# A change to a kernel

A Trainium2 kernel in raw Bass. Each change is traced through the code before it is run; then its result is given, and at the end why.

## The inputs

From the reference program:

~~~python
D_MODEL = 1024
BATCH = 1
SEQ = 512
DEPTH = 1
GRID_W = 64
CTX_LEN = 256
D_MIX = D_MODEL
ML_HEADS = 4
ML_HEAD_DIM = 128
ML_WIDTH = ML_HEADS * ML_HEAD_DIM
HG_HEADS = 4
HG_HEAD_DIM = 128
HG_WIDTH = HG_HEADS * HG_HEAD_DIM
ML_COLS = 4 * ML_WIDTH + 4 * ML_HEADS
HG_COLS = 5 * HG_WIDTH
IN_COLS = ML_COLS + HG_COLS
CONV_W = 3
D_FF = 2816
ML_CHUNK = 64
HG_CHUNK = 32
N_MOD = 6
EPS = 1e-6
F32 = jnp.float32
DEPTH_2 = 2
SB_HEADS = 4
SB_HEAD_DIM = 64
Q_BLOCK = 128
RET_HEADS = 4
RET_QK_DIM = 64
RET_V_DIM = 128
RET_CHUNK = 128
ROPE_BASE = 10000.0
POOL_GROUPS = 4
POOL_GROUP_DIM = 64
POOL_WINDOWS = (2, 4, 8, 16)
N_BRANCHES = 3
SB_W = SB_HEADS * SB_HEAD_DIM
RET_QK_W = RET_HEADS * RET_QK_DIM
RET_V_W = RET_HEADS * RET_V_DIM
POOL_W = POOL_GROUPS * POOL_GROUP_DIM
SPLITS = (SB_W, SB_W, SB_W, RET_QK_W, RET_QK_W, RET_V_W, RET_V_W, POOL_W, N_BRANCHES * D_MODEL)
D_IN = SB_W * 3 + RET_QK_W * 2 + RET_V_W * 2 + POOL_W + N_BRANCHES * D_MODEL
def setup_inputs(seed=0):
    out = dict(first_inputs(seed))
    for name, value in second_inputs(seed + 1).items():
        if name != "x":
            out[name + "_2"] = value
    return out
def setup_inputs(seed=0):
    import zlib
    import numpy as np
    out = dict(_drawn_inputs(seed))
    spreads = {}
    factors = {'mlstm_norm_w': 3.033,
     'hgrn_lb_logits': 8.0,
     'g_ffn1_2': 4.332,
     'pool_scale_2': 23.045,
     'g_ffn2_2': 38.364,
     'g_final_2': 22.72,
     'g_mix_2': 4.499}
    for name, (base, spread) in spreads.items():
        noise = np.random.default_rng([zlib.crc32(name.encode()), seed]).standard_normal(out[name].shape)
        drawn = base * np.exp(spread * noise) if base else spread * noise
        out[name] = __import__('jax').numpy.asarray(drawn.astype(out[name].dtype))
    for name, factor in factors.items():
        out[name] = (out[name] * factor).astype(out[name].dtype)
    return out
~~~

## The kernel

This version passes the check below. Parts that the changes do not touch are left out, as marked.

~~~python
from contextlib import ExitStack
import concourse.bass as bass
import numpy as np
from concourse import mybir
F32 = mybir.dt.float32
F32R = mybir.dt.float32r
U8 = mybir.dt.uint8
ALU = mybir.AluOpType
ACT = mybir.ActivationFunctionType
P = 128
D = 1024
KD = D // P
T = 512
# ... lines 14 to 17 left out
SLAB = 256
SB_HEADS, SB_DIM = 4, 64
RET_HEADS, RET_DIM = 4, 64
# ... lines 21 to 25 left out
PAD = 16
LIVE = [T - P * j for j in range(TT)]
LIVE_AT = [sum(LIVE[:j]) for j in range(TT)]
LIVE_ALL = sum(LIVE)
CT = 256
CTT = CT // P
TA = T + CT
TAT = TA // P
GRID = (T // 64, 64)
ML_HEADS, HG_HEADS = 4, 4
# ... lines 36 to 39 left out
N_MOD = 6
MOD_TILES = N_MOD * KD
MOD_W = 2 * D
# ... lines 43 to 49 stand in the diff
        ("mk", ML_W + SLAB), ("mv", 2 * ML_W + SLAB), ("mo", 3 * ML_W + SLAB)]
       + [(n, HG_AT + o + e) for n, o in (("hq", 0), ("zf", ML_W), ("zb", 2 * ML_W), ("hv", 3 * ML_W), ("hg", 4 * ML_W)) for e in (0, SLAB)])
MV_AT, GATE_AT, MO_AT, CONV_SLABS = (1, 8), 2, (5, 9), (0, 4, 6, 7)
IN1_SLABS = len(IN1)
OUT1_SLABS = D // SLAB
COL_AT, n_col = {}, 0
for name_, width_ in (("g_ffn1", 16), ("g_mix", 16), ("g_ffn2", 16), ("g_final", 8), ("pool_scale", 4), ("norm1", 8), ("norm2", 8),
# ... lines 57 to 61 left out
HG_N = 2 * HG_HEADS
HG_STEPS = 6 * 2 * HG_HEADS + HG_HEADS
MOD_AT = (2, 5, 6, 8, 10, 11, 12, 16, 17, 18, 19, 22, 24, 25, 26)
# ... lines 65 to 70 stand in the diff
uses_, ctx_uses_ = [0, 1], [0, 0]
for i_, (name_, _) in enumerate(IN1):
    p_ = (0, 1, 0, 0, 1, 0, 1, 0, 1, 0)[i_] if i_ < 10 else i_ % 2
# ... lines 74 to 98 left out
LATC = (slice(CT, TA), slice(0, T))
CTXC = (slice(0, CT), slice(T, TA))
# ... lines 101 to 142 left out
def build(nc, io):
    with ExitStack() as ctx:
        base = [(nc.sbuf_base + 63) // 64 * 64]
        def place(name, shape, dt, at=None):
            size = int(np.prod(shape[1:])) * (1 if dt == U8 else 4)
            if at is None:
                at = base[0]
                base[0] = (at + size + 63) // 64 * 64
            return nc.alloc_sbuf_tensor_at(name, shape, dt, offset=at)
        def sem(name):
            return ctx.enter_context(nc.semaphore(name))
        x = place("x", [P, KD, T], F32)
        hh = place("hh", [P, KD, T], F32R)
        hl = place("hl", [P, KD, T], F32R)
        raw_at = base[0]
        raw = [place(f"raw{b}", [P, 8, SLAB], F32) for b in range(2)]
        whi = [place(f"whi{b}", [P, 8, SLAB], F32R) for b in range(2)]
# ... lines 160 to 166 stand in the diff
        sum1 = place("sum1", [P, KD // 2, P], F32, arena + 16 * TILE)
        sum3 = place("sum3", [P, KD // 2, P], F32, arena + 17 * TILE)
        snap71 = place("snap71", [P, T], F32, arena + 18 * TILE)
        snap5 = place("snap5", [P, HALF_T], F32, arena + 19 * TILE)
        snapq = place("snapq", [P, HALF_T], F32, arena + 19 * TILE + TILE // 2)
        hid = place("hid", [P, KF, T], F32, arena + KF * TILE)
        tdiff = place("tdiff", [P, 4, KD // 2, HALF_T], F32, arena + (KF + 6) * TILE)
        ygain = place("ygain", [P, KD, T], F32, arena + (KF + 14) * TILE)
# ... lines 175 to 177 left out
        sq = [place(f"sq{b}", [P, T], F32, scratch + b * TILE) for b in range(2)]
        std = place("std", [P, T], F32, scratch + 2 * TILE)
        rstd = place("rstd", [P, T], F32, scratch + 3 * TILE)
        ident = place("ident", [P, P], F32)
# ... lines 182 to 189 left out
        silc = place("silc", [P, KD, 32], F32)
        modc = place("modc", [P, MOD_TILES, 2], F32)
        wsc = place("wsc", [P, 3, KD], F32)
# ... lines 193 to 204 left out
        ch = tile_at("ch", [P, KD, CT], 0, F32R)
        cl = tile_at("cl", [P, KD, CT], 4, F32R)
        cx = tile_at("cx", [P, KD, CT], 8)
        xn = tile_at("xn", [P, KD, T], 0)
        modrow = [place("modrow0", [P, MOD_W // 4], F32, raw_at - 4 * TILE), place("modrow1", [P, MOD_W // 4], F32, int(raw_at - 2.75 * TILE))]
# ... lines 210 to 213 left out
        GI = [tile_at(f"gi{d}", [32 * d + 4, TA], 28.0625 + 1.5 * d)[32 * d:32 * d + 4] for d in range(2)]
        GF = [tile_at(f"gf{d}", [32 * d + 4, TA], 31.0625 + 1.5 * d)[32 * d:32 * d + 4] for d in range(2)]
# ... lines 216 to 279 left out
        sp_ = tile_at("sp", [P, LIVE_ALL], 27)
# ... lines 281 to 315 left out
        pm = [ctx.enter_context(nc.psum_tensor(f"pm{b}", [P, 2, T], F32)) for b in range(2)]
        pa = [ctx.enter_context(nc.psum_tensor(f"pa{b}", [P, T], F32)) for b in range(4)]
        raw_loaded = [sem("raw_loaded0"), sem("raw_loaded1")]
# ... lines 319 to 321 left out
        pm_free = [sem("pm_free0"), sem("pm_free1")]
        sq_done, sq_added, sq_summed, std_done, rstd_done = sem("sq_done"), sem("sq_added"), sem("sq_summed"), sem("std_done"), sem("rstd_done")
        hn_done, hh_done, hl_done = sem("hn_done"), sem("hh_done"), sem("hl_done")
# ... lines 325 to 327 left out
        x_act, x_dve = sem("x_act"), sem("x_dve")
        const_loaded, const_made = sem("const_loaded"), sem("const_made")
# ... lines 330 to 337 stand in the diff
        gates_copied, gact, gstep, gtr, gcol_done = (
            sem("gates_copied"), sem("gact"), sem("gstep"), sem("gtr"), sem("gcol_done"))
# ... lines 340 to 374 left out
        def cols(name, at, n=1):
            return col[:, COL_AT[name] + at:COL_AT[name] + at + n]
        def mod_col(part, k, ctx_=0):
            return modc[:, KD * part + k, ctx_:ctx_ + 1]
# ... lines 379 to 400 left out
        def ret_scores(p, j):
            if j == 2:
                return pm[0][:, p, 0:LIVE[2]]
            bank = pa[2 * p + (j > 0)]
# ... lines 405 to 407 left out
        def conv_channels(c):
            name, at = IN1[CONV_SLABS[c]]
            return at // P
        def mod_turned_to(n):
            tiles = slice(MOD_TILES1 * n, MOD_TILES1 * n + MOD_TILES1)
            bias = cols("b_mod", MOD_TILES1 * n, MOD_TILES1).rearrange("p (g t o) -> p t g o", g=4, o=1).to_broadcast([P, 4, 4, 2])
            return modc[:, tiles, :].rearrange("p (g t) j -> p t g j", g=4), bias
        def mod_columns(bank):
            return bank[:, 0:2 * MOD_TILES1].rearrange("p (t g j) -> p t g j", t=4, j=2)
# ... lines 417 to 435 left out
        def level_keys(h, m):
            half = 2 ** m
            return by_halves(hkeys[:], TA * h, HG_HEADS * TA + half, T // (2 * half), half)
        def level_queries(h, m, c):
            half = 2 ** m
# ... lines 441 to 491 left out
        def slab_view(w, l, c0):
            return w[l].rearrange("(k p) n -> p k n", p=P)[:, :, c0:c0 + SLAB] if isinstance(c0, int) else \
                w[l].rearrange("(k p) n -> p k n", p=P)[:, :, bass.ds(c0, SLAB)]
        block = ctx.enter_context(nc.Block())
        @block.sync
        def _(sp):
            def down_loads(s1, w):
                with sp.Fori(0, KD // 2) as j:
                    for b in range(2):
                        for i in range(2):
                            sp.wait_ge(split_done, s1 + 2 * b + i - 1 + 4 * j)
                            sp.sem_inc(stick, 1)
                            sp.dma_start(raw[i][:].rearrange("p k n -> p (k n)")[:, 0:DOWN_K * P].rearrange("p (k n) -> p k n", n=P),
                                         w[b][:, :, bass.ds(2 * P * j + P * i, P)]).then_inc(raw_loaded[i], 16)
# ... lines 506 to 521 stand in the diff
                if i >= 2:
                    sp.wait_ge(split_done, 2 + i - 1)
                if name == "gate":
                    sp.dma_start(raw[i % 2][:].rearrange("p k n -> p (k n)")[:, 0:KD // 2 * P], io["w_gate"][c0]).then_inc(raw_loaded[i % 2], 16)
                else:
                    sp.dma_start(raw[i % 2][:], slab_view(io["w_in"], 0, c0)).then_inc(raw_loaded[i % 2], 16)
            for i in range(KD, MOD_LOADS):
# ... lines 529 to 532 left out
                else:
                    sp.wait_ge(mod_used, i - 2)
                b = mod_buffer(i)
                sp.dma_start(modbuf[b], wm[i % KD][:, MOD_W * (i // KD):MOD_W * (i // KD) + MOD_W]).then_inc(mod_loaded[b], 16)
                if i == 2 * KD - 1:
                    sp.wait_ge(mod_used, KD + 1)
                    sp.dma_start(raw[0][:], slab_view(io["w_out"], 0, 0)).then_inc(raw_loaded[0], 16)
            for i in range(1, OUT1_SLABS):
                if i == 1:
                    sp.wait_ge(mod_used, MOD_LOADS - 2)
                else:
                    sp.wait_ge(split_done, OUT1_AT + i - 1)
                sp.dma_start(raw[i % 2][:], slab_view(io["w_out"], 0, SLAB * i)).then_inc(raw_loaded[i % 2], 16)
# ... lines 546 to 567 left out
            def mix(l):
# ... lines 569 to 584 left out
                with sp.Fori(0, 2) as j:
                    for b in range(2):
                        sp.wait_ge(split_done, s0 + 26 + b - 1 + 2 * j)
                        sp.sem_inc(stick, 1)
                        sp.dma_start(raw[b][:], slab_view(io["w_out_2"], l, SLAB * (2 * j + b))).then_inc(raw_loaded[b], 16)
# ... lines 590 to 594 left out
            for k0, k1, scaled in ((0, 4, (2, 1)), (4, 6, (3, 2)), (6, 8, (5, 2))):
                for e in range(2):
                    sp.wait_ge(out_copied[e], scaled[e])
                if k0 == 0:
                    sp.wait_ge(out_copied[2], 1)
                sp.dma_start(ov[:, :, P * k0:P * k1], oy[:, :, P * k0:P * k1]).then_inc(out_stored, 16)
# ... lines 601 to 608 left out
            return n
        @block.gpsimd
        def _(pool):
            nc.gpsimd.memset(ones[:], 1.0).then_inc(const_made, 1)
            nc.gpsimd.memset(eps[:], EPS).then_inc(const_made, 1)
            nc.gpsimd.memset(silc[:], 0.0).then_inc(const_made, 1)
            nc.gpsimd.memset(zrow[:], 0.0).then_inc(const_made, 1)
            pool.sem_inc(split_done, 2)
            pool.sem_inc(slab_used, 2)
            def split(idx, b, loaded, n=8 * SLAB):
                pool.wait_ge(raw_loaded[b], 16 * loaded)
                pool.wait_ge(slab_used, idx - 1)
                pool.sem_inc(tick, 1)
                r, h, o = (a[b][:].rearrange("p k n -> p (k n)")[:, 0:n] for a in (raw, whi, wlo))
# ... lines 623 to 628 left out
            def seven_split(b, loaded, g):
                pool.wait_ge(raw_loaded[b], 16 * loaded)
# ... lines 631 to 639 left out
                for o, src, c in ((W_A11, weight_part(b, 0, 0), ACT_A11), (W_S1, sum1[:], ACT_S1), (W_A12, weight_part(b, 0, 1), ACT_A12), (W_A22, weight_part(b, 1, 1), ACT_A22)):
                    pool.wait_ge(st_act, event(N_ACT, g, c))
                    pool.sem_inc(tick, 1)
                    nc.gpsimd.tensor_tensor(operand(wlo, o), src, operand(whi, o).bitcast(F32), ALU.subtract).then_inc(st_pool, 1)
# ... lines 644 to 672 left out
            def mix(l):
# ... lines 674 to 680 left out
                    split(s0 + 12 + 4 * j, 0, n0 + 2 + 2 * j)
                    split(s0 + 13 + 4 * j, 1, n1 + 4 + 4 * j)
                with pool.Fori(0, 2) as j:
# ... lines 684 to 691 stand in the diff
                pool.wait_ge(first_split, 2 * len(FIRST_PIECES))
                pool.sem_inc(hi_done, 1)
                pool.sem_inc(split_done, 1)
            for i, (name, _) in enumerate(IN1):
# ... lines 696 to 698 left out
                if i == 1:
                    pool.wait_ge(mod_used, KD)
                    nc.gpsimd.memset(mv[:, :, :, HEAD_DIM:], 1.0).then_inc(mv_ones, 1)
                split(2 + i, i % 2, i // 2 + 1, KD // 2 * P if name == "gate" else 8 * SLAB)
            def split_parts(idx, b, loaded):
                pool.wait_ge(raw_loaded[b], 16 * loaded)
# ... lines 705 to 718 left out
            def factor(h, m):
# ... lines 720 to 726 left out
                to = factors(h, m) if m < LEVELS else lend[:, :, h, :]
                nc.gpsimd.tensor_tensor(to, two[:, :, :, 0], two[:, :, :, 1], ALU.mult).then_inc(hd_made, 1)
            def keys(n):
                h, m = hg_level(n)
                half = 2 ** m
# ... lines 732 to 769 left out
            def hidden_low(q, j):
                pool.wait_ge(hidden_done, 2 + 2 * j)
                pool.sem_inc(tick, 1)
                at = slice(2 * j, 2 * j + 2) if isinstance(j, int) else bass.ds(2 * j, 2)
# ... lines 774 to 802 left out
        def act_squares(act, n, src, W):
            for k in range(KD):
                if 8 * n + k >= 2:
                    act.wait_ge(sq_added, 8 * n + k - 1)
                nc.scalar.activation(sq[k % 2][:, 0:W], src[:, k, :], ACT.Square).then_inc(sq_done, 1)
        def act_high(k, gain):
            at = bass.ds(k, 1)
            nc.scalar.activation(hh[:, at, :], x[:, at, :], ACT.Copy, scale=col[:, bass.ds(gain + k, 1)]).then_inc(hh_done, 1)
# ... lines 811 to 820 left out
        def act_root(act, n, W=T, rstd=rstd):
            nc.scalar.preload_act_table_set("natural_log_exp_and_others")
            act.wait_ge(sq_summed, n + 1)
            nc.scalar.activation(rstd[:, 0:W], pa[0][:, 0:W], ACT.Ln, bias=eps[:], scale=1.0 / D).then_inc(std_done, 1)
            act.wait_ge(std_done, n + 1)
            nc.scalar.activation(rstd[:, 0:W], rstd[:, 0:W], ACT.Exp, scale=-0.5).then_inc(rstd_done, 1)
        @block.scalar
# ... lines 828 to 834 stand in the diff
                act.wait_ge(ho_ready, h + 1)
                nc.scalar.activation(head_sq(h), bank, ACT.Square).then_inc(t_sq, 1)
            def head_root(h, bank):
                act.wait_ge(t_ss, h + 1)
                nc.scalar.activation(head_sq(h), bank, ACT.Ln, bias=eps[:], scale=1.0 / HEAD_DIM).then_inc(t_std, 1)
                act.wait_ge(t_std, 2 * h + 1)
                nc.scalar.activation(bank, head_sq(h), ACT.Exp, scale=-0.5).then_inc(t_std, 1)
            def head_high(h):
                act.wait_ge(t_step, h + 1)
# ... lines 844 to 874 stand in the diff
                    nc.scalar.activation(lat, pm[p][:].rearrange("p a (b c) -> p (a b) c", b=2), ACT.Copy).then_inc(pm_free[p], 1)
                    nc.scalar.activation(ctx_, pa[p][:].rearrange("p (b c) -> p b c", b=2), ACT.Copy).then_inc(ctx_free[p], 1)
                def values(i, e):
# ... lines 878 to 880 left out
                    nc.scalar.activation(mv[:, 0:TT, hs, 0:HEAD_DIM], pm[p][:].rearrange("p a (b h c) -> p (a b) h c", b=2, h=2), ACT.Copy).then_inc(
                        pm_free[p], 1)
                    nc.scalar.activation(mv[:, TT:TAT, hs, 0:HEAD_DIM], pa[p][:].rearrange("p (b h c) -> p b h c", b=2, h=2), ACT.Copy).then_inc(
                        ctx_free[p], 1)
                def centre(c):
# ... lines 886 to 890 left out
                    for t, ctx_ in ((0, False), (0, True), (1, True), (1, False)) if is_k else ((0, False), (1, False)):
                        src, dst = (pa[p][:, CT * t:CT * t + CT], cacc[t][:, T:TA]) if ctx_ else (pm[p][:, t, :], cacc[t][:, 0:T])
                        nc.scalar.activation(dst, src, ACT.Copy, scale=cols("ml_conv", 8 * 4 + conv_channels(c) + t)).then_inc(ml_centre, 1)
                def conv_out(c):
                    i = CONV_SLABS[c]
                    dst, w = (mk, TA) if IN1[i][0] == "mk" else (mq, T)
                    act.wait_ge(conv_step, CONV_AT[c + 1])
                    for t in range(2):
                        nc.scalar.activation(dst[:, conv_channels(c) % 4 + t, :], cacc[t][:, 0:w], ACT.Silu).then_inc(conv_silu, 1)
# ... lines 900 to 909 left out
                for g in range(4):
                    d, rows = g // 2, slice(32 * g, 32 * g + 4)
                    dst = (GI, GF)[g % 2][d]
# ... lines 913 to 930 left out
                for d in range(2):
                    act.wait_ge(gtr, d + 1)
                    turned, ends = pa[2 + d][:, 0:TAT * ML_HEADS], pa[2 + d][:, TAT * ML_HEADS:(TAT + TT) * ML_HEADS]
# ... lines 934 to 969 left out
                def scaled(h):
# ... lines 971 to 1024 left out
                for i in range(10, IN1_SLABS):
# ... lines 1026 to 1035 left out
                    elif name in ("hq", "hg"):
                        dst = hq if name == "hq" else hg
# ... lines 1038 to 1049 left out
                def blocks(n):
# ... lines 1051 to 1054 left out
                    for g in range(P // w):
                        rows, c = slice(w * g, w * g + w), slice(w * (g ^ 1), w * (g ^ 1) + w)
# ... lines 1057 to 1423 left out
        def dve_square(v, n, i, done, start=False, W=T):
# ... lines 1425 to 1436 left out
        def dve_down(v, n, s1, add, low=None):
# ... lines 1438 to 1457 left out
        def _(v):
# ... lines 1459 to 1596 left out
            def hgrn():
# ... lines 1598 to 1600 left out
                for d in range(2):
                    for e in range(2):
# ... lines 1603 to 1606 left out
                        for h in (2 * e, 2 * e + 1):
# ... lines 1608 to 1610 left out
                            for c in range(CTT):
                                at = T + P * c
                                to, f = (ctmp[:, P * c:P * c + P - 1][:, ::-1], hf[0][:, h, at + 1:at + P][:, ::-1]) if d == 0 else (
# ... lines 1614 to 1619 left out
                            at = P if d == 0 else P - 1
# ... lines 1621 to 1653 left out
                def queries(n):
                    h, m = hg_level(n)
                    half = 2 ** m
# ... lines 1657 to 1664 left out
                def states(n):
                    h, d = n // 2, n % 2
                    _, b, _, fifth = hg_set(n)
                    to = st[h % 2][d]
# ... lines 1669 to 1683 left out
                def mod_rest(r):
                    v.wait_ge(mod_turned, r + 2)
                    to, bias = mod_turned_to(r + 1)
# ... lines 1687 to 1711 left out
                nc.vector.scalar_tensor_tensor(wsc[:, 2, :], modc[:, KD * 4:KD * 5, 0], 1.0, cols("norm2", 0, KD), ALU.add, ALU.mult).then_inc(mod_added, 1)
# ... lines 1713 to 1723 left out
                head_norm(3, out_bank1(3))
                hgrn_low(3)
# ... lines 1726 to 1732 stand in the diff
                        if k:
                            v.wait_ge(sq_added, m)
# ... lines 1735 to 1758 stand in the diff
                                v.wait_ge(hl_done, KD * n + k - 1)
# ... lines 1760 to 1768 stand in the diff
                for i in range(OUT1_SLABS):
                    p = i % 2
                    for t in range(2):
# ... lines 1772 to 1778 left out
                        if k == KD - 1:
                            for e, done in ((0, x_mixed), (1, pm_free[p])):
                                part = slice(T // 2 * e, T // 2 * e + T // 2)
                                nc.vector.scalar_tensor_tensor(x[:, k, part], pm[p][:, t, part], mod_col(2, k), x[:, k, part], ALU.mult, ALU.add).then_inc(done, 1)
                            continue
                        nc.vector.scalar_tensor_tensor(x[:, k, :], pm[p][:, t, :], mod_col(2, k), x[:, k, :], ALU.mult, ALU.add).then_inc(
# ... lines 1785 to 1812 left out
                def up_conv(q, j):
                    for b in range(2):
                        c0 = CONV1 + 16 * b + 32 * j
                        for e, tap in enumerate(t_ for t_ in range(9) if t_ != 4):
                            for i in range(2):
                                src, at = tap_views(image(up_bank(q, b, i)), tap)
                                dst = image(gated[q][b][:, i, :])[:, at[0], at[1]]
# ... lines 1820 to 1859 left out
            def ffn(l, f):
# ... lines 1861 to 1865 left out
                def half(k, t):
# ... lines 1867 to 1887 left out
                def product(j):
                    v.wait_ge(pm_free[1], u0 + 1 + j)
                    v.wait_ge(usilu_done, q + 1 + j)
                    at = slice(2 * j, 2 * j + 2) if isinstance(j, int) else bass.ds(2 * j, 2)
# ... lines 1892 to 2017 left out
            def mix(l):
# ... lines 2019 to 2045 left out
                def rotate(i, parts=(0, 1)):
                    dst = (q_r, k_r)[i]
# ... lines 2048 to 2058 left out
                lo, hi = slice(0, 64), slice(64, 128)
                W = PAD + T
# ... lines 2061 to 2146 left out
                def decayed(h):
                    m, p = RET_HEADS * l + h, h % 2
                    for n_, j in enumerate(RET_ORDER):
# ... lines 2150 to 2152 left out
                        done = nc.vector.tensor_tensor(aret[p][:, LIVE_AT[j]:LIVE_AT[j] + LIVE[j]], ret_scores(p, j), decay[:, h, 0:LIVE[j]], ALU.mult)
# ... lines 2154 to 2193 left out
                BRANCH_FIRST = [r[0] + 2, r[1] + 3]
                def merge(j):
                    p, done = (0, BRANCH_FIRST) if isinstance(j, int) and j == 0 else (1, [r[0] + 3 + 3 * j, r[1] + 2 + 3 * j])
# ... lines 2197 to 2241 left out
                v.sem_inc(hn_done, KD)
# ... lines 2243 to 2247 left out
            nc.tensor.matmul(out, wh, ah, start=start, stop=False)
            nc.tensor.matmul(out, wh, al, start=False, stop=False)
            return nc.tensor.matmul(out, wl, ah, start=False, stop=stop)
        @block.tensor
        def _(pe):
            pe.wait_ge(const_loaded, 16 * 2)
            pe.wait_ge(const_made, 4)
            def norm(n, W=T):
                if n:
                    pe.wait_ge(std_done, n)
                pe.wait_ge(sq_added, 8 * n + KD)
                nc.tensor.matmul(pa[0][:, 0:W], ones[:], std[:, 0:W], start=True, stop=True).then_inc(sq_summed, 1)
            def two_norms():
                pe.wait_ge(sq_added, 8 * NORMS1 + KD)
                nc.tensor.matmul(pa[1][:], epsm[:], std[:], start=True, stop=False)
                nc.tensor.matmul(pa[1][:], ones[:], std2[:], start=False, stop=True).then_inc(sq_summed, 1)
                nc.tensor.matmul(pa[0][:], ones[:], std[:], start=True, stop=True).then_inc(sq_summed, 1)
            def slab_first(b, use, nh, slab):
                pe.wait_ge(hi_done, slab - 1)
                for k in range(KD):
                    pe.wait_ge(hl_done, 8 * nh + k + 1)
                    for i in range(2):
                        for src in (hh, hl):
                            nc.tensor.matmul(pm[use][:, i, :], whi[b][:, k, P * i:P * i + P], src[:, k, :], start=k == 0 and src is hh, stop=False)
                pe.wait_ge(split_done, slab + 1)
                for i in range(2):
# ... lines 2274 to 2281 stand in the diff
                    for i in range(2):
                        nc.tensor.matmul(pm[0][:, i, :], whi[0][:, k, P * i:P * i + P], hh[:, k, :], start=k == 0, stop=False)
                    pe.wait_ge(first_split, 2 * piece + 2)
                    for i in range(2):
                        nc.tensor.matmul(pm[0][:, i, :], wlo[0][:, k, P * i:P * i + P], hh[:, k, :], start=False, stop=False)
                    pe.wait_ge(hl_done, k + 1)
                    for i in range(2):
                        last = nc.tensor.matmul(pm[0][:, i, :], whi[0][:, k, P * i:P * i + P], hl[:, k, :], start=False, stop=k == KD - 1)
                return last
# ... lines 2291 to 2315 left out
            def turned(k):
# ... lines 2317 to 2464 left out
            def in1(i, between=None):
# ... lines 2466 to 2480 left out
                elif name in ("mv", "hv"):
# ... lines 2482 to 2486 left out
                        between()
                    pe.wait_ge(hl_done, 2 * KD)
# ... lines 2489 to 2495 stand in the diff
                        last = slab_t(b, hh, hl, p, KD, between)
                    if name in ("mk", "zf", "zb"):
                        pe.wait_ge(hl_done, 2 * KD)
                        last = context_t(b, p, between)
                last.then_inc(slab_used, 1)
            def modulation(first_, end):
# ... lines 2502 to 2519 stand in the diff
                    last = nc.tensor.matmul(bank[:, 8 * t:8 * t + 8].rearrange("p (g j) -> p g j", g=4), row[:, P * t:P * t + P], which, start=True, stop=True)
                last.then_inc(mod_turned, 1)
            def head_sum(h, bank):
                pe.wait_ge(t_sq, h + 1)
                nc.tensor.matmul(bank, ones[:], head_sq(h), start=True, stop=True).then_inc(t_ss, 1)
            def mlstm():
                def gate_columns(part):
# ... lines 2527 to 2529 left out
                    for d in range(2):
                        rows = slice(32 * d, 32 * d + 4)
                        pe.wait_ge(gstep, 6 * d + 6)
                        for t in range(TAT):
                            at = LATC[d].start + P * t if t < TT else CTXC[d].start + P * (t - TT)
# ... lines 2535 to 2542 left out
                def scores(s):
# ... lines 2544 to 2546 left out
                    at = T + P * i if i < 2 else P * (i - 2)
# ... lines 2548 to 2555 left out
                def turned(h):
# ... lines 2557 to 2742 left out
            def first():
                def idle(n):
                    for _ in range(n):
                        nc.tensor.matmul(pm[0][:, 0, 0:P], ident[:], ident[:], start=True, stop=True)
                def square_sum(n, acc, w):
                    pe.wait_ge(sq_added, KD * n + KD)
# ... lines 2749 to 2763 stand in the diff
                for i in range(11, IN1_SLABS):
                    in1(i)
                hgrn()
# ... lines 2767 to 2843 left out
            def mix(l):
# ... lines 2845 to 2864 left out
                for h in range(SB_HEADS):
# ... lines 2866 to 2871 left out
                    for j in range(TT):
                        k, q, rows = (k_sw, q_sw, op) if j in (1, 2) else (k_sb, q_sb, hp)
# ... lines 2874 to 2993 left out
    half = RET_DIM // 2
# ... lines 2995 to 3003 left out
    for at in (0, 32):
# ... lines 3005 to 3020 left out
    for at in range(0, P, 32):
        gate[:, at:at + ML_HEADS] = g["mlstm_gate_b"][0].reshape(4, ML_HEADS)
    rows = [g["g_ffn1_2"], g["g_mix_2"], g["g_ffn2_2"], g["g_final_2"], g["pool_scale_2"], g["norm1_w"], g["norm2_w"], g["final_norm_w"],
            np.stack([g["c"][0].reshape(KD, P), g["c_ctx"].reshape(KD, P)], 1), g["mlstm_norm_w"], g["hgrn_norm_w"], g["hgrn_lb_logits"],
            g["b_mod"], g["mlstm_conv_w"], g["ffn_conv_w"], gate]
# ... lines 3026 to 3030 left out
    arrays, io = {}, {}
# ... lines 3032 to 3040 left out
        io[name] = nc.dram_tensor("in_" + name, a.shape, mybir.dt.from_np(a.dtype), kind="ExternalInput").ap()
# ... lines 3042 to 3045 left out
~~~

## The check

Each version is built for the chip and then run in the instruction-level simulator with its race detector on. The run must end, and the outputs must be finite and agree with the reference within bounds. A version can fail by a data race, a semaphore race, a deadlock, NaN or inf, wrong values, a read of memory that it has not written, or a refusal by the build. The simulator fills memory that was never written with NaN and refuses most reads of bytes that still belong to an earlier tile. The race detector takes semaphore waits and drains, with what follows from them, as order. Queue order serves between TensorE's matmuls and transposes, except in the row-tile case below; on another engine it does not order a compute instruction's write after an earlier compute instruction's read, whatever the distance. It also counts as data races, when nothing orders them, two engines on one PSUM bank and 32-partition quadrant, reads included; two matmuls from different row tiles of one tiling mode into one bank and quadrant; and two Pool instructions in which different Q7 cores both read or both write the same 16 partitions, the cores being counted from each operand's start partition. A wait on an engine's compute instruction covers its earlier compute instructions. Most reads of SBUF or PSUM bytes last written under another tensor's name are refused, padding included.

## Change 1, to the kernel above

~~~diff
--- before.py
+++ after.py
@@ -43,7 +43,8 @@
 MOD_PARTS = N_MOD * D // MOD_W
 MOD_TILES1 = 2 * KD
 MOD_LOADS = MOD_PARTS * KD
-MOD_GROUP = (0, 0, 0, 0, 1, 1, 2, 3)
+MOD_GROUP = (0, 0, 0, 0, 0, 0, 1, 1, 2, 2, 2, 2, 2, 2, 3, 3)
+FIRST_GROUP, FIRST_K = 1, 4
 FIRST_PIECES = ((0, 1), (1, 2), (2, 4), (4, 6), (6, 8))
 LEVELS = 7
 IN1 = ([("mq", 0), ("mv", 2 * ML_W), ("gate", 0), ("gate", 1), ("mq", SLAB), ("mo", 3 * ML_W), ("mk", ML_W),
@@ -65,6 +66,8 @@
 HG_SLOTS = LEVELS * HG_HEADS
 HG_PAIRS = HG_SLOTS // 2
 DIAG_SLOT = (None, None, 8, 10)
+def mod_arrivals(b):
+    return 16 * (MOD_GROUP.count(b) + (b == FIRST_GROUP))
 def mod_buffer(i):
     return 0 if i == KD else 1 + (i - KD - 1) % 3
 IN1_P, IN1_USE, IN1_CTX = [], [], []
@@ -160,7 +163,7 @@
         wlo = [place(f"wlo{b}", [P, 8, SLAB], F32R) for b in range(2)]
         arena = base[0]
         TILE = 4 * T
-        modraw = [place(f"modraw{k}", [P, MOD_W], F32, arena + (12 + 4 * k) * TILE if k < 7 else raw_at - 8 * TILE) for k in range(KD)]
+        modraw = [place(f"modraw{k}", [P, MOD_W], F32, arena + (12 + 4 * k) * TILE if k < 7 else raw_at + 12 * TILE) for k in range(KD)]
         uh = place("uh", [P, KF, T], F32R)
         ul = place("ul", [P, KF, T], F32R)
         tsets = place("tsets", [P, 4, KD // 2, 2, HALF_T], F32R, arena)
@@ -330,8 +333,9 @@
         x_loaded, ctx_loaded = sem("x_loaded"), sem("ctx_loaded")
         xn_done, first_split = sem("xn_done"), sem("first_split")
         mod_row, mod_turned = sem("mod_row"), sem("mod_turned")
-        mod_loaded, mod_used, mod_in, mod_done, lb_step, lb_exp = (
-            [sem(f"mod_loaded{k}") for k in range(KD // 2)], sem("mod_used"), sem("mod_in"), sem("mod_done"), sem("lb_step"), sem("lb_exp"))
+        full_made = sem("full_made")
+        mod_loaded, mod_used, mod_step, mod_done, lb_step, lb_exp = (
+            [sem(f"mod_loaded{k}") for k in range(KD // 2)], sem("mod_used"), sem("mod_step"), sem("mod_done"), sem("lb_step"), sem("lb_exp"))
         ctx_free = [sem("ctx_free0"), sem("ctx_free1")]
         ml_centre, conv_step, conv_silu = (
             sem("ml_centre"), sem("conv_step"), sem("conv_silu"))
@@ -506,16 +510,22 @@
             for dst, name in ((col, "cols"), (ident, "c_ident")):
                 sp.dma_start(dst[:], io[name]).then_inc(const_loaded, 16)
             sp.dma_start(x[:].rearrange("p k t -> p (k t)"), io["xT"]).then_inc(x_loaded, 16)
+            wm = io["w_mod"][0].rearrange("(k p) n -> k p n", p=P)
+            def mod_columns_of(half, k):
+                for_half = [a.rearrange("p (e h c) -> p h e c", e=2, h=2)[:, half] for a in (modraw[k][:], wm[k][:, 0:MOD_W])]
+                sp.dma_start(*for_half).then_inc(mod_loaded[MOD_GROUP[KD * half + k]], 16)
+            first_w = raw[0][:].rearrange("p k n -> p (k n)")
+            for k in range(KD):
+                if k == KD - 2:
+                    sp.dma_start(first_w[:, 0:FIRST_K * SLAB], io["w_first"][:, 0:FIRST_K * SLAB]).then_inc(mod_loaded[FIRST_GROUP], 16)
+                mod_columns_of(0, k)
             sp.dma_start(cx[:].rearrange("p k t -> p (k t)"), io["ctxT"]).then_inc(ctx_loaded, 16)
-            wm = io["w_mod"][0].rearrange("(k p) n -> k p n", p=P)
             for k in range(KD):
-                sp.dma_start(modraw[k][:], wm[k][:, 0:MOD_W]).then_inc(mod_loaded[MOD_GROUP[k]], 16)
-            sp.dma_start(raw[0][:].rearrange("p k n -> p (k n)"), io["w_first"]).then_inc(raw_loaded[0], 16)
+                mod_columns_of(1, k)
+            sp.dma_start(first_w[:, FIRST_K * SLAB:], io["w_first"][:, FIRST_K * SLAB:]).then_inc(raw_loaded[0], 16)
             for i, (name, c0) in enumerate(IN1):
                 if i == 0:
                     continue
-                if i == 1:
-                    sp.wait_ge(raw_loaded[0], 16)
                 if i == 2:
                     for dst, const in ((bsel, "c_bsel"), (mlmask, "c_mlmask")):
                         sp.dma_start(dst[:], io[const]).then_inc(masks_loaded, 16)
@@ -684,8 +694,10 @@
                     split(s0 + 26 + 2 * j, 0, n0 + 9 + j)
                     split(s0 + 27 + 2 * j, 1, n1 + 17 + j)
             def split_first():
-                pool.wait_ge(raw_loaded[0], 16)
+                pool.wait_ge(mod_loaded[FIRST_GROUP], mod_arrivals(FIRST_GROUP))
                 for i, (k0, k1) in enumerate(FIRST_PIECES):
+                    if k0 == FIRST_K:
+                        pool.wait_ge(raw_loaded[0], 16)
                     nc.gpsimd.tensor_scalar(whi[0][:, k0:k1, :], raw[0][:, k0:k1, :], 1.0, 1.0, ALU.mult, ALU.mult).then_inc(first_split, 1)
                     pool.wait_ge(first_split, 2 * i + 1)
                     nc.gpsimd.tensor_tensor(wlo[0][:, k0:k1, :], raw[0][:, k0:k1, :], whi[0][:, k0:k1, :].bitcast(F32), ALU.subtract).then_inc(first_split, 1)
@@ -828,7 +840,7 @@
         def _(act):
             act.wait_ge(const_loaded, 16 * 2)
             act.wait_ge(const_made, 3)
-            nc.scalar.activation(silc[:, :, 0:2], cols("c", 0, 16).rearrange("p (k j) -> p k j", j=2), ACT.Silu).then_inc(mod_in, 1)
+            nc.scalar.activation(silc[:, :, 0:2], cols("c", 0, 16).rearrange("p (k j) -> p k j", j=2), ACT.Silu).then_inc(mod_step, 1)
             act.wait_ge(lb_step, 3)
             nc.scalar.activation(lbe[:], lbe[:], ACT.Exp).then_inc(lb_exp, 1)
             def head_square(h, bank):
@@ -844,31 +856,47 @@
                 nc.scalar.activation(yh_h[:, h, 0:T], hq[:, h, :], ACT.Copy).then_inc(t_hi, 1)
             def first():
                 nc.scalar.preload_act_table_set("natural_log_exp_and_others")
-                for n, (src, loaded, w) in enumerate(((x, x_loaded, T), (cx, ctx_loaded, CT))):
+                def squares(n):
+                    src, loaded, w = ((x, x_loaded, T), (cx, ctx_loaded, CT))[n]
                     act.wait_ge(loaded, 16)
                     for k in range(KD):
                         m = KD * n + k
                         if m >= 4:
                             act.wait_ge(sq_added, m - 3)
                         nc.scalar.activation(sqs[m % 4][:, 0:w], src[:, k, :], ACT.Square).then_inc(sq_done, 1)
-                for n, (acc, w) in enumerate(((std, T), (rstd, CT))):
+                def roots(n):
+                    acc, w = ((std, T), (rstd, CT))[n]
                     act.wait_ge(sq_summed, n + 1)
                     nc.scalar.activation(acc[:, 0:w], pa[n][:, 0:w], ACT.Ln, bias=eps[:], scale=1.0 / D).then_inc(std_done, 1)
                     act.wait_ge(std_done, n + 1)
                     nc.scalar.activation(pa[n][:, 0:w], acc[:, 0:w], ACT.Exp, scale=-0.5).then_inc(rstd_done, 1)
-                act.wait_ge(mod_used, KD)
-                nc.scalar.activation(modrow[0][:], pm[1][:, 0, :], ACT.Copy).then_inc(mod_row, 1)
-                act.wait_ge(mod_done, 3)
-                for n, (src, hi, w) in enumerate(((xn, hh, T), (cx, ch, CT))):
-                    act.wait_ge(xn_done, KD * n + KD)
-                    if n:
-                        act.wait_ge(hn_done, KD // 2)
-                    for k in range(KD):
+                def highs(n, k0, k1):
+                    src, hi, w = ((xn, hh, T), (cx, ch, CT))[n]
+                    for k in range(k0, k1):
+                        act.wait_ge(xn_done, KD * n + k + 1)
                         nc.scalar.activation(hi[:, k, :], src[:, k, :], ACT.Identity, bias=mod_col(0, k, n), scale=wsc[:, n, k:k + 1]).then_inc(hh_done, 1)
                         if k % 2:
                             if KD * n + k >= 2:
                                 act.wait_ge(hl_done, KD * n + k - 1)
-                            nc.scalar.activation(pa[3][:, 0:w], src[:, k, :], ACT.Identity, bias=mod_col(0, k, n), scale=wsc[:, n, k:k + 1]).then_inc(xn_done, 1)
+                            nc.scalar.activation(pa[3][:, 0:w], src[:, k, :], ACT.Identity, bias=mod_col(0, k, n), scale=wsc[:, n, k:k + 1]).then_inc(full_made, 1)
+                squares(0)
+                roots(0)
+                act.wait_ge(mod_step, 2)
+                for g in (0, 2):
+                    rows = slice(32 * g, 32 * g + 32)
+                    nc.scalar.activation(modrow[0][rows, :], pm[1][rows, 0, :], ACT.Copy).then_inc(mod_step, 1)
+                act.wait_ge(mod_done, 3)
+                highs(0, 0, FIRST_K)
+                squares(1)
+                act.wait_ge(mod_used, KD)
+                for g in (1, 3):
+                    rows = slice(32 * g, 32 * g + 32)
+                    nc.scalar.activation(modrow[0][rows, :], pm[1][rows, 0, :], ACT.Copy).then_inc(mod_step if g == 1 else mod_row, 1)
+                roots(1)
+                act.wait_ge(mod_done, 6)
+                highs(0, FIRST_K, KD)
+                act.wait_ge(hn_done, KD // 2)
+                highs(1, 0, KD)
                 def tokens(i, lat, ctx_):
                     p = IN1_P[i]
                     act.wait_ge(slab_used, 2 + i + 1)
@@ -1726,7 +1754,8 @@
                 v.wait_ge(mod_added, MOD_PARTS)
             def first():
                 lower_bounds()
-                for n, (acc, w) in enumerate(((std, T), (rstd, CT))):
+                def square_sums(n):
+                    acc, w = ((std, T), (rstd, CT))[n]
                     for k in range(KD):
                         m = KD * n + k
                         v.wait_ge(sq_done, m + 1)
@@ -1735,24 +1764,26 @@
                             nc.vector.tensor_tensor(acc[:, 0:w], acc[:, 0:w], sqs[m % 4][:, 0:w], ALU.add).then_inc(sq_added, 1)
                         else:
                             nc.vector.tensor_copy(acc[:, 0:w], sqs[m % 4][:, 0:w]).then_inc(sq_added, 1)
-                for n, (src, dst, w) in enumerate(((x, xn, T), (cx, cx, CT))):
+                def normalized(n, k0, k1):
+                    src, dst, w = ((x, xn, T), (cx, cx, CT))[n]
                     v.wait_ge(rstd_done, n + 1)
-                    for k in range(KD):
+                    for k in range(k0, k1):
                         nc.vector.tensor_tensor(dst[:, k, :], src[:, k, :], pa[n][:, 0:w], ALU.mult).then_inc(xn_done, 1)
-                v.wait_ge(mod_turned, 1)
-                to, bias = mod_turned_to(0)
-                turned = mod_columns(pm[1][:, 1, :])
-                raised = pm[1][:, 1, 4 * MOD_TILES1:5 * MOD_TILES1]
-                nc.vector.tensor_tensor(raised.rearrange("p (j g t) -> p t g j", g=2, t=4), turned[:, :, 2:4, :], bias[:, :, 2:4, :], ALU.add).then_inc(mod_done, 1)
-                nc.vector.tensor_tensor(to[:, :, 0:2, :], turned[:, :, 0:2, :], bias[:, :, 0:2, :], ALU.add).then_inc(mod_done, 1)
-                v.wait_ge(mod_done, 2)
-                gain = cols("norm1", 0, KD).rearrange("p (o k) -> p o k", o=1).to_broadcast([P, 2, KD])
-                nc.vector.scalar_tensor_tensor(wsc[:, 0:2, :], raised.rearrange("p (j k) -> p j k", j=2), 1.0, gain, ALU.add, ALU.mult).then_inc(mod_done, 1)
-                v.wait_ge(mod_done, 3)
-                v.sem_inc(pm_free[1], 1)
-                for n, (src, hi, lo, w) in enumerate(((xn, hh, hl, T), (cx, ch, cl, CT))):
-                    v.wait_ge(xn_done, KD * n + KD)
-                    for k in range(KD):
+                def mod_columns_made(half):
+                    to, bias = mod_turned_to(0)
+                    turned = mod_columns(pm[1][:, 1, :])
+                    raised = pm[1][:, 1, 4 * MOD_TILES1:5 * MOD_TILES1]
+                    at, scaled, ks = slice(half, half + 1), slice(2 + half, 3 + half), slice(FIRST_K * half, FIRST_K * half + FIRST_K)
+                    nc.vector.tensor_tensor(raised.rearrange("p (j g t) -> p t g j", g=2, t=4)[:, :, at, :], turned[:, :, scaled, :], bias[:, :, scaled, :], ALU.add).then_inc(mod_done, 1)
+                    nc.vector.tensor_tensor(to[:, :, at, :], turned[:, :, at, :], bias[:, :, at, :], ALU.add).then_inc(mod_done, 1)
+                    v.wait_ge(mod_done, 3 * half + 2)
+                    gain = cols("norm1", 0, KD).rearrange("p (o k) -> p o k", o=1)[:, :, ks].to_broadcast([P, 2, FIRST_K])
+                    nc.vector.scalar_tensor_tensor(wsc[:, 0:2, ks], raised.rearrange("p (j k) -> p j k", j=2)[:, :, ks], 1.0, gain, ALU.add, ALU.mult).then_inc(mod_done, 1)
+                    v.wait_ge(mod_done, 3 * half + 3)
+                def lows(n, k0, k1):
+                    src, hi, lo, w = ((xn, hh, hl, T), (cx, ch, cl, CT))[n]
+                    v.wait_ge(xn_done, KD * n + k1)
+                    for k in range(k0, k1):
                         full = pa[2 + k % 2][:, 0:w]
                         if k % 2 == 0:
                             if KD * n + k >= 2:
@@ -1760,9 +1791,22 @@
                             nc.vector.tensor_scalar(full, src[:, k, :], wsc[:, n, k:k + 1], mod_col(0, k, n), ALU.mult, ALU.add).then_inc(hn_done, 1)
                             v.wait_ge(hn_done, KD // 2 * n + k // 2 + 1)
                         else:
-                            v.wait_ge(xn_done, 2 * KD + KD // 2 * n + k // 2 + 1)
+                            v.wait_ge(full_made, KD // 2 * n + k // 2 + 1)
                         v.wait_ge(hh_done, KD * n + k + 1)
                         nc.vector.tensor_tensor(lo[:, k, :], full, hi[:, k, :].bitcast(F32), ALU.subtract).then_inc(hl_done, 1)
+                square_sums(0)
+                normalized(0, 0, FIRST_K)
+                v.wait_ge(mod_step, 5)
+                mod_columns_made(0)
+                lows(0, 0, FIRST_K)
+                normalized(0, FIRST_K, KD)
+                square_sums(1)
+                v.wait_ge(mod_turned, 1)
+                mod_columns_made(1)
+                v.sem_inc(pm_free[1], 1)
+                lows(0, FIRST_K, KD)
+                normalized(1, 0, KD)
+                lows(1, 0, KD)
                 v.sem_inc(hn_done, KD)
                 mlstm()
                 hgrn()
@@ -2274,8 +2318,8 @@
                     for k in range(KD):
                         last = nc.tensor.matmul(pm[use][:, i, :], wlo[b][:, k, P * i:P * i + P], hh[:, k, :], start=False, stop=k == KD - 1)
                 return last
-            def slab_opening():
-                for k in range(KD):
+            def slab_opening(a, b):
+                for k in range(a, b):
                     piece = [k0 <= k < k1 for k0, k1 in FIRST_PIECES].index(True)
                     pe.wait_ge(first_split, 2 * piece + 1)
                     pe.wait_ge(hh_done, k + 1)
@@ -2489,7 +2533,7 @@
                     last = context_tok(b, p)
                 else:
                     if i == 0:
-                        last = slab_opening()
+                        last = slab_opening(FIRST_K, KD)
                     elif i == GATE_AT + 2:
                         last = slab_late(b, p, 2 + i + 1)
                     else:
@@ -2502,18 +2546,30 @@
                 for i in range(first_, end):
                     k = i % KD
                     if i < KD:
-                        pe.wait_ge(mod_loaded[MOD_GROUP[k]], 16 * MOD_GROUP.count(MOD_GROUP[k]))
+                        pe.wait_ge(mod_loaded[MOD_GROUP[KD + k]], mod_arrivals(MOD_GROUP[KD + k]))
                         src, out = modraw[k][:], pm[1][:, 0, :]
                     else:
                         b = mod_buffer(i)
-                        pe.wait_ge(mod_loaded[b], 16 * (MOD_GROUP.count(b) + sum(mod_buffer(j) == b for j in range(KD, i + 1))))
+                        pe.wait_ge(mod_loaded[b], mod_arrivals(b) + 16 * sum(mod_buffer(j) == b for j in range(KD, i + 1)))
                         src, out = modbuf[b], pm[0][:, 1, :]
                         if k == 0 and i > KD:
                             pe.wait_ge(mod_added, i // KD - 1)
-                    for g in range(4):
+                    for g in range(4) if i >= KD else (1, 3):
                         last = nc.tensor.matmul(out[32 * g:32 * g + 32, :], silc[:, k, :], src[:, T * g:T * g + T], start=k == 0, stop=k == KD - 1)
                     last.then_inc(mod_used, 1)
                     yield
+            def modulation_half():
+                for k in range(KD):
+                    pe.wait_ge(mod_loaded[MOD_GROUP[k]], mod_arrivals(MOD_GROUP[k]))
+                    for g in (0, 2):
+                        last = nc.tensor.matmul(pm[1][32 * g:32 * g + 32, 0, :], silc[:, k, :], modraw[k][:, T * g:T * g + T], start=k == 0, stop=k == KD - 1)
+                last.then_inc(mod_step, 1)
+            def half_turn(groups, bank, done):
+                for t in range(4):
+                    for g in groups:
+                        rows = slice(32 * g, 32 * g + 32)
+                        last = nc.tensor.matmul(bank[:, 8 * t + 2 * g:8 * t + 2 * g + 2], modrow[0][rows, P * t:P * t + P], ident[rows, 32 * g:32 * g + 2], start=True, stop=True)
+                last.then_inc(done, 1)
             def mod_turn(row, bank):
                 which = ident[:].rearrange("p (g c) -> p g c", g=4)[:, :, 0:2]
                 for t in range(4):
@@ -2749,15 +2805,19 @@
                     nc.tensor.matmul(pa[n][:, 0:w], ones[:], acc[:, 0:w], start=True, stop=True).then_inc(sq_summed, 1)
                 square_sum(0, std, T)
                 idle(8)
-                pe.wait_ge(mod_in, 1)
+                pe.wait_ge(mod_step, 1)
+                modulation_half()
+                idle(4)
+                pe.wait_ge(mod_step, 4)
+                half_turn((0, 2), pm[1][:, 1, :], mod_step)
+                idle(5)
+                slab_opening(0, FIRST_K)
                 for k, _ in enumerate(modulation(0, KD)):
-                    if k == 3:
+                    if k == 5:
                         square_sum(1, rstd, CT)
-                    if k == 6:
-                        idle(4)
+                pe.wait_ge(mod_step, 6)
                 pe.wait_ge(mod_row, 1)
-                mod_turn(modrow[0], pm[1][:, 1, :])
-                idle(5)
+                half_turn((1, 3), pm[1][:, 1, :], mod_turned)
                 for i in range(4):
                     in1(i)
                 mlstm()
~~~

### Trace

1. Hunks in order.
- `MOD_GROUP` grows to 16 entries; `FIRST_GROUP, FIRST_K = 1, 4`.
- `mod_arrivals(b)` is new.
- `modraw7` moves to `raw_at + 12 * TILE`.
- `full_made` is new; `mod_in` becomes `mod_step`.
- SP: `modraw` loads in two column halves, `w_first` in two DMAs; `sp.wait_ge(raw_loaded[0], 16)` goes.
- Pool `split_first`: waits on `mod_loaded[1]`, then on `raw_loaded[0]` at `k0 == 4`.
- ScalarE `first`: reordered; `modrow[0]` is copied from `pm[1][rows, 0, :]` by quadrant.
- VectorE `first`: reordered; `mod_columns_made(half)` reads and writes `pm[1][:, 1, :]`.
- TensorE: `slab_opening(a, b)`, `modulation_half`, and `half_turn`, which replaces the first `mod_turn`.

2. Counts. `mod_arrivals` gives 96, 48, 96, 32 for groups 0 to 3.
Group 0 is half 0, k 0..5: six DMAs, 96. Group 1 is the first `w_first` piece plus half 0, k 6 and 7: 48. Group 2 is half 1, k 0..5: 96. Group 3 is half 1, k 6 and 7: 32.
Every wait in `modulation_half`, `modulation(0, KD)` and `split_first` names a full total. For `i >= KD` the wait is `mod_arrivals(b) + 16 * sum(...)`, which carries the same base. The counts agree.

3. The half views. `MOD_W` = 2048, so `"p (e h c) -> p h e c"` has c = 512. Half 0 is columns 0..511 and 1024..1535, which are `T * g` for g = 0, 2. Half 1 is g = 1, 3. `modulation_half` reads `(0, 2)` and `modulation` reads `(1, 3)`, each behind its own group.

4. `modraw7`. TILE = 2048 bytes. Each `raw` and `whi` is 8 × 256 × 4 = 8192 bytes = 4 TILE: raw0 at 0..4, raw1 4..8, whi0 8..12, whi1 12..16. So `modraw7` now covers `whi[1]` exactly.
Can Pool write `whi[1]` before TensorE has read `modraw7`? The first printed writer is `split(3, 1, ...)` at i = 1, behind `pool.wait_ge(mod_used, KD)`. The eighth `mod_used` increment sits on the last matmul of k = 7. That wait orders the overwrite. Lines 696 to 698 are left out.

5. The removed `sp.wait_ge(raw_loaded[0], 16)`. Can a second increment meet Pool's wait for 16? The next `raw[0]` load is i = 2, behind `split_done >= 3`. Pool presets 2 and adds the third after `first_split` reaches 10, which follows its own `raw_loaded[0]` wait. The i = 1 load uses `raw[1]` and `raw_loaded[1]`, so no count is ambiguous.

6. `mod_step` by hand: 1 Silu (ScalarE); 2 `modulation_half`, behind `mod_step >= 1`; 3 and 4 the copies g = 0, 2, behind 2; 5 `half_turn((0, 2))`, behind 4; 6 the copy g = 1, behind `mod_done >= 3`, which follows VectorE's wait for 5. The chain is linear, and each wait has one way of being met.

7. `half_turn((0, 2), pm[1][:, 1, :], mod_step)`. `pm[1]` is `[P, 2, T]` fp32, so `[:, 1, :]` is one 2 KiB bank. The matmuls run:
- t=0, g=0: operands `modrow[0][0:32, 0:128]` and `ident[0:32, 0:2]`, out `bank[:, 0:2]`.
- t=0, g=2: operands `modrow[0][64:96, 0:128]` and `ident[64:96, 64:66]`, out `bank[:, 4:6]`.
- t=1, g=0: partitions 0..31 again, out `bank[:, 8:10]`.
- t=3, g=2, the last: out `bank[:, 28:30]`.

Each has K = 32 and M = 128, so each output spans all four quadrants of that bank. The Trainium skill, "TensorE: Matmul & The Clock Gate", states that the row of a tile position comes from the partition where `lhsT` and `rhs` start, and that small-K matmuls in distinct row groups run concurrently. Here g = 0 is row tile 0 and g = 2 is row tile 64, in the same 32-row tiling mode.
Does anything separate them? The loop holds no wait and no drain, and only `last.then_inc(done, 1)` follows the eighth matmul. The Trainium skill, "PSUM — Partial Sum Buffer", states that different row tiles may not access one bank at the same time, and that with 1 to 2 columns the chip gives silently wrong sums. Disjoint columns do not help. The check grants no queue order across row tiles and counts this pair as a data race.
The old `mod_turn` used `row[:, P * t:P * t + P]` over all 128 partitions, a single row tile. The conflict is new, and it exists between the first two matmuls on every schedule.

8. Does anything stop the run before step 7's matmuls? `square_sum(0)` needs `sq_added >= 8` from `square_sums(0)`, which follows `squares(0)`. `modulation_half` needs the Silu and the DMAs only. Its matmuls have K = 128 and write quadrants 0 and 2 of bank `pm[1][:, 0, :]`, one row tile. ScalarE copies exactly those quadrants behind `mod_step >= 2`. `half_turn` reads `modrow[0]` rows 0..31 and 64..95, both written by increments 3 and 4.
`modrow[0]` sits at `raw_at - 4 * TILE`, one TILE long, inside `hl` (which spans `raw_at - 8 * TILE` to `raw_at`), so it covers `hl[:, 4]`. That slice is written in `lows(0, 4, 8)`, after `mod_turned >= 1`. Operand start partitions 0, 32, 64, 96 are legal tile rows. TensorE reaches `half_turn`.

9. `mod_columns_made(0)` reads `turned[:, :, 2:3]` and `[:, :, 0:1]`, the columns 8t+4 and 8t written in step 7. `raised` is columns 64..79, written for g-slot 0 and read as k 0..3. It runs behind `mod_step >= 5`. The second `half_turn` writes this bank behind `mod_step >= 6`, which follows `mod_done >= 3`, so VectorE has finished with it. `half_turn((1, 3))` repeats step 7's conflict with row tiles 32 and 96.

10. Deadlock test after the first turn. `highs(0, 0, 4)` needs `xn_done` 1..4 from `normalized(0, 0, 4)`. At k = 3 it needs `hl_done >= 2`, which `lows` gives after `full_made >= 1`. `squares(1)` waits on `sq_added` up to 12, and VectorE reaches `square_sums(1)` after `lows(0, 0, 4)`. TensorE at k = 5 needs `sq_added >= 16`; ScalarE waits for `mod_used >= 8` only after `squares(1)`. `highs(0, 4, 8)` follows `mod_done >= 6`, which follows `mod_turned`. No cycle appears in the printed waits.

11. `xn` occupies arena tiles 0..8 and `cx` tiles 8..12; `ch` and `cl` alias `xn`. `highs(1)` writes `ch` over `xn[:, 0:4]` behind `hn_done >= 4`, which covers VectorE's even-k reads. ScalarE's own odd-k reads are covered through `xn_done >= 9`, which VectorE raises after waiting `full_made >= 4`. `slab_opening(0, 4)` opens groups in `pm[0]`; the `idle` calls that write `pm[0][:, 0, 0:P]` all come before it, since the `idle(4)` at k = 6 is gone.

12. Weighing. The semaphore counts, the new alias of `modraw7` and the reordered normalisation all close on printed waits. The one finding is step 7: consecutive matmuls from row tiles 0 and 64 into bank `pm[1][:, 1, :]`, all quadrants, with no wait between them. It is certain on every schedule and is met at the first `half_turn`. A builder check that refuses the pair earlier cannot be excluded, but nothing printed shows one. The run is expected to stop on a data race in PSUM.

Verdict before the run: it fails with a data race (chance of passing: 7 in 100).

### Result

The version failed with a data race.

~~~text
PsumBankConflict: PSUM bank conflict (core 0): PE WRITE(pm1) and the earlier PE WRITE(pm1) both use PSUM bank 3, partitions 0-31, and nothing orders them: the earlier instruction is PE instruction #30 and engine PE is only synchronized with PE instructions through #25. PSUM collision: two Tensor Engine matmuls from different row tiles (stationary operands at SBUF partitions 0 and 64, tiling mode 32x128) write the same PSUM bank quadrant (partitions 0-127 and 0-127) without ordering. The PE array runs different row tiles of one tiling mode concurrently; on trn2 this is NRT error 1004 (PSUM_COLLISION) at 4 or more fp32 columns per matmul and silently wrong sums at 1-2 columns.
Prior Instruction I-10993 :  PE Matmult wait:S[mod_step]>=4 out=[dt.float32@pm1_set+512:[[1024, 128], [1, 2]]] in=[dt.float32@ident_84_set:[[128, 32], [1, 2]], dt.float32@modrow0_112_set:[[512, 32], [1, 128]]] start_tensor_calc=True stop_tensor_calc=True tile_size=(32, 128) tile_position=(0, 0) 
Current Instruction I-10994 :  PE Matmult out=[dt.float32@pm1_set+516:[[1024, 128], [1, 2]]] in=[dt.float32@ident_84_set+8256:[[128, 32], [1, 2]], dt.float32@modrow0_112_set+32768:[[512, 32], [1, 128]]] start_tensor_calc=True stop_tensor_calc=True tile_size=(32, 128) tile_position=(64, 0) 
~~~

## Trying a fix

Step 7 found it. Instructions I-10993 and I-10994 are its t=0, g=0 and t=0, g=2 matmuls: SBUF partitions 0 and 64, `pm1` bank 3, outputs at columns 0 and 4 of the bank. A repair must cover both `half_turn` calls, since step 9's groups (1, 3) repeat the slip; here it orders the row tiles within each.

~~~diff
--- before.py
+++ after.py
@@ -1797,5 +1797,5 @@
                 square_sums(0)
                 normalized(0, 0, FIRST_K)
-                v.wait_ge(mod_step, 5)
+                v.wait_ge(mod_step, 6)
                 mod_columns_made(0)
                 lows(0, 0, FIRST_K)
@@ -2565,8 +2565,11 @@
                         last = nc.tensor.matmul(pm[1][32 * g:32 * g + 32, 0, :], silc[:, k, :], modraw[k][:, T * g:T * g + T], start=k == 0, stop=k == KD - 1)
                 last.then_inc(mod_step, 1)
-            def half_turn(groups, bank, done):
-                for t in range(4):
-                    for g in groups:
-                        rows = slice(32 * g, 32 * g + 32)
+            def half_turn(groups, bank, parted, done):
+                for g in groups:
+                    rows = slice(32 * g, 32 * g + 32)
+                    if g != groups[0]:
+                        last.then_inc(mod_step, 1)
+                        pe.wait_ge(mod_step, parted)
+                    for t in range(4):
                         last = nc.tensor.matmul(bank[:, 8 * t + 2 * g:8 * t + 2 * g + 2], modrow[0][rows, P * t:P * t + P], ident[rows, 32 * g:32 * g + 2], start=True, stop=True)
                 last.then_inc(done, 1)
@@ -2810,5 +2813,5 @@
                 idle(4)
                 pe.wait_ge(mod_step, 4)
-                half_turn((0, 2), pm[1][:, 1, :], mod_step)
+                half_turn((0, 2), pm[1][:, 1, :], 5, mod_step)
                 idle(5)
                 slab_opening(0, FIRST_K)
@@ -2816,7 +2819,7 @@
                     if k == 5:
                         square_sum(1, rstd, CT)
-                pe.wait_ge(mod_step, 6)
+                pe.wait_ge(mod_step, 7)
                 pe.wait_ge(mod_row, 1)
-                half_turn((1, 3), pm[1][:, 1, :], mod_turned)
+                half_turn((1, 3), pm[1][:, 1, :], 8, mod_turned)
                 for i in range(4):
                     in1(i)
~~~

Four matmuls of one row tile finish before the other tile starts. No semaphore is added: `mod_step` counts 5 after g = 0, 6 after g = 2, 7 for ScalarE's g = 1 copy and 8 after g = 1 on TensorE, so the waits become 5, 6, 7 and 8. Each later increment follows the wait before it. Between the calls, `mod_done >= 3` orders row tiles 64 and 32. Aliases in left-out lines, such as the place of `sqs`, could hide another fault. Chance of passing: 80 in 100.

The patched version passed the check.

The run confirms the rewritten `half_turn` in both calls, with the shifted `mod_step` counts, in the simulator; the patched version was not run on a chip. The patch cures the fault: one wait per call separates the two row tiles. It gives up the overlap of tiles 0 and 64, and of 32 and 96, and keeps the rest of the change. The doubt about `sqs` rested on left-out lines, and no fault appeared there.

## Why change 1 failed

The Trainium skill, "PSUM — Partial Sum Buffer", gives the rule that decides the case: different row tiles may not use one PSUM bank at the same time, and at 1 to 2 columns per matmul the chip gives silently wrong sums. The results could therefore be wrong on a chip too. Before the change, `mod_turn` read all 128 partitions of the row, so every matmul of the first turn used one row tile and queue order was enough.

The trace in hindsight. Step 7 decided it, and it holds. The result settles step 12's doubt: the build did not refuse the pair.

Step 4 rested partly on left-out lines, and step 10 covered printed waits only. The patched version keeps that alias and, apart from the renumbered `mod_step` waits and the one added in `half_turn`, those waits. Its pass supports both steps in the simulator.

The failing run stopped before `half_turn((1, 3))` of step 9. The patched version orders that call in the same way, so its conflict was never shown by a run of its own.

To carry over. When a change gives matmuls operands that start in different row groups of one tiling mode, check whether any two of them, consecutive or not, write the same PSUM bank and quadrant with nothing that makes the later one wait until the earlier one has finished. Disjoint columns and TensorE queue order do not separate different row tiles.
